# A change to a kernel

A Trainium2 kernel in raw Bass. Each change is traced through the code before it is run; then its result is given, and at the end why.

## The inputs

From the reference program:

~~~python
D_MODEL = 2048
BATCH = 1
SEQ = 512
DEPTH = 1
DEC_BATCH = 1
DEC_SEQ = 32
PAST_LEN = 256
CHUNK = 64
N_META = 16
MIX_WIDTH = D_MODEL
HEAD_DIM = 128
ATTN_WIDTH = MIX_WIDTH // 2
CONV_WIDTH = MIX_WIDTH - ATTN_WIDTH
N_HEADS = ATTN_WIDTH // HEAD_DIM
CONV_GROUP = 128
CONV_K = 3
D_FF = ((8 * D_MODEL // 3 + 255) // 256) * 256
IN_WIDTH = 3 * ATTN_WIDTH + 3 * CONV_WIDTH
SPLITS = [ATTN_WIDTH, 2 * ATTN_WIDTH, 3 * ATTN_WIDTH, 3 * ATTN_WIDTH + CONV_WIDTH, 3 * ATTN_WIDTH + 2 * CONV_WIDTH]
Q_BLOCK = 128
EPS = 1e-6
SB_SCALE = HEAD_DIM ** -0.5
kernel_name = "hymba_stickbreak_shortconv_stream_step"
_drawn_inputs = setup_inputs
def setup_inputs(seed: int = 0) -> dict:
    key = jax.random.key(seed)
    ks = jax.random.split(key, 20)
    f32 = jnp.float32
    def nrm(k, shape, scale):
        return jax.random.normal(k, shape, f32) * scale
    def gain(k, shape):
        return 1.0 + 0.05 * jax.random.normal(k, shape, f32)
    return {
        "x_prompt": nrm(ks[0], (BATCH, SEQ, D_MODEL), 1.0),
        "x_sample": nrm(ks[1], (DEC_BATCH, DEC_SEQ, D_MODEL), 1.0),
        "cache_k": nrm(ks[2], (DEPTH, DEC_BATCH, PAST_LEN, N_HEADS, HEAD_DIM), 1.0),
        "cache_v": nrm(ks[3], (DEPTH, DEC_BATCH, PAST_LEN, N_HEADS, HEAD_DIM), 1.0),
        "state_conv": nrm(ks[4], (DEPTH, DEC_BATCH, CONV_K - 1, CONV_WIDTH), 1.0),
        "meta": nrm(ks[5], (N_META, D_MODEL), 1.0),
        "w_in": nrm(ks[6], (DEPTH, D_MODEL, IN_WIDTH), D_MODEL ** -0.5),
        "w_out": nrm(ks[7], (DEPTH, MIX_WIDTH, D_MODEL), MIX_WIDTH ** -0.5),
        "conv_w": nrm(ks[8], (DEPTH, CONV_K, CONV_WIDTH), CONV_K ** -0.5),
        "g_pre_mix": gain(ks[9], (DEPTH, D_MODEL)),
        "g_post_mix": gain(ks[10], (DEPTH, D_MODEL)),
        "g_attn_out": gain(ks[11], (DEPTH, ATTN_WIDTH)),
        "g_conv_out": gain(ks[12], (DEPTH, CONV_WIDTH)),
        "g_pre_ffn": gain(ks[13], (DEPTH, D_MODEL)),
        "g_post_ffn": gain(ks[14], (DEPTH, D_MODEL)),
        "w_gate": nrm(ks[15], (DEPTH, D_MODEL, D_FF), D_MODEL ** -0.5),
        "w_up": nrm(ks[16], (DEPTH, D_MODEL, D_FF), D_MODEL ** -0.5),
        "w_down": nrm(ks[17], (DEPTH, D_FF, D_MODEL), D_FF ** -0.5),
    }
def setup_inputs(seed=0):
    import zlib
    import numpy as np
    out = dict(_drawn_inputs(seed))
    spreads = {}
    factors = {}
    for name, (base, spread) in spreads.items():
        noise = np.random.default_rng([zlib.crc32(name.encode()), seed]).standard_normal(out[name].shape)
        drawn = base * np.exp(spread * noise) if base else spread * noise
        out[name] = __import__('jax').numpy.asarray(drawn.astype(out[name].dtype))
    for name, factor in factors.items():
        out[name] = (out[name] * factor).astype(out[name].dtype)
    return out
~~~

## The kernel

This version passes the check below. Parts that the changes do not touch are left out, as marked.

~~~python
from contextlib import ExitStack
import concourse.bass as bass
from concourse import mybir
F32 = mybir.dt.float32
F32R = mybir.dt.float32r
ALU = mybir.AluOpType
ACT = mybir.ActivationFunctionType
P = 128
EPS = 1e-6
def build_layer(nc, x_prompt, x_sample, cache_k, cache_v, state_conv, meta, w_in, w_out, conv_w,
                g_pre_mix, g_post_mix, g_attn_out, g_conv_out, g_pre_ffn, g_post_ffn,
                w_gate, w_up, w_down,
# ... lines 13 to 27 left out
    DFF = w_gate.shape[2]
# ... lines 29 to 42 left out
    KH = KC // 2
    TH = (T - NMETA) // 2
    TL = 2 * TH
    FF = DFF // P
    STEPS = FF
    RING_T = 4
    B11, B21, T2, T3, T1, T4, B22 = range(7)
    A11, A12, S2, S3, S1, A22, S4 = range(7)
# ... lines 51 to 55 left out
    assert 2 * sum(KBS) == FF and KH == 8 and TL == T - NMETA and max(KBS) == 4
# ... lines 57 to 72 left out
    with ExitStack() as ctx:
# ... lines 74 to 77 left out
        def sem(name):
            return ctx.enter_context(nc.semaphore(name))
# ... lines 80 to 84 left out
        resid = misc[:, :].rearrange("p (c t) -> p c t", c=KC)
# ... lines 86 to 123 left out
        XS_AT = {A11: 0, A12: 2, S2: 1, S3: 3, S1: 4, A22: 5, S4: 6}
        xs = [sb_at(f"xs{x}", 17408 * XS_AT[x], [P, 2, KH, TH], F32R) for x in range(7)]
        s2_raw = sb_at("s2_raw", 69632, [P, KH, TH])
        s1_raw = sb_at("s1_raw", 112640, [P, KH, TH])
        second_panel = sb_at("second_panel", 104448, [P, KH, 2 * P])
        panels = [sb_at("panel0", 121856, [P, KH, 2 * P]), sb_at("panel1", 173056, [P, KH, 2 * P]),
                  sb_at("panel2", 181248, [P, KH, 2 * P])]
        t2_raw = sb_at("t2_raw", 130048, [P, KH, P])
        m1, u2, m7 = ([sb_at(f"{name}_{odd}", (at, at_odd)[odd], [P, TH]) for odd in range(2)]
                      for name, at, at_odd in (("m1", 134144, 171264), ("u2", 135232, 209024), ("m7", 170176, 136320)))
        t_hi = sb_at("t_hi", 137408, [P, RING_T, KH * P], F32R)
        t_lo = sb_at("t_lo", 153792, [P, RING_T, KH * P], F32R)
        h2_sq = [sb_at(f"h2_sq{t}", (0, 52224)[t], [P, KC, TH]) for t in range(2)]
        gate = sb_at("gate", 189440, [P, 4, TH])
        hid = sb_at("hid", 193792, [P, 7, TH])
# ... lines 139 to 141 left out
        HID_OF = {A11: 1, A12: 2, S2: 5, S3: 0, S1: 4, A22: 3, S4: 6}
        xd = sb_at("xd", 0, [P, XD, 2, max(KBS), TH], F32R)
        y_parts = [sb_at("y_left", 104448, [P, KH, TL]), sb_at("y_right", 189440, [P, KH, TL])]
# ... lines 145 to 151 left out
        def y_of(c):
            return y_parts[c // KH][:, c % KH, :]
        ff_scr = [nc.dram_tensor(f"ff_{part}_scr", (P, 7, FF // 2, TH), F32, kind="Internal").ap()
# ... lines 155 to 176 left out
        x_loaded = [[sem(f"x_loaded{j}_{h}") for h in range(3)] for j in range(QB + 1)]
# ... lines 178 to 236 left out
        bank_b_clear = sem("bank_b_clear")
        c_scaled = sem("c_scaled")
        u_ends = sem("u_ends")
        conv_step = sem("conv_step")
        ulast_turned = sem("ulast_turned")
        ulast_copied = sem("ulast_copied")
        conv_stored = sem("conv_stored")
        mix_hi = sem("mix_hi")
        mix_late = sem("mix_late")
        mix_split = [sem("mix_split0"), sem("mix_split1")]
        h_loaded = sem("h_loaded")
        scaled = sem("scaled")
        h2_made = sem("h2_made")
        h2_stored = sem("h2_stored")
        h2_squared = sem("h2_squared")
        out_copied = sem("out_copied")
# ... lines 253 to 258 stand in the diff
        second_loaded = sem("second_loaded")
        t_made = sem("t_made")
        tile_hi = sem("tile_hi")
        tile_lo = sem("tile_lo")
        product_done = sem("product_done")
        m1_copied = sem("m1_copied")
        u2_copied = sem("u2_copied")
        m7_copied = sem("m7_copied")
        c11_made = sem("c11_made")
        c22_made = sem("c22_made")
        c21_made = sem("c21_made")
        silu_made = sem("silu_made")
        c12_up = sem("c12_up")
        hid_made = sem("hid_made")
        hid_summed = sem("hid_summed")
        hid_rounded = sem("hid_rounded")
        hid_split = sem("hid_split")
        hid_stored = sem("hid_stored")
# ... lines 277 to 319 left out
        def rest_of_weights(phase, k, engine=nc.vector):
            t = tile_no(phase, k)
            engine.wait_ge(hi_ready, t + 1)
            engine.tensor_tensor(w_lo[:, k % SLOTS, :], raw_slot(k),
                                 w_hi[:, k % SLOTS, :].bitcast(F32), ALU.subtract).then_inc(lo_ready, 1)
# ... lines 325 to 341 left out
        LAST = STEPS - 1
        first_pair = [sum(KBS[:b]) for b in range(len(KBS) + 1)]
        PRE = 4
        def products_by(step, q):
            if step == 1 and q <= B21:
                return q + 3
            return 7 * step + q + (3 if step == 0 and q > B21 else 1)
        def ring(step, q):
            return 7 * step + q - (2 if step == 0 else PRE)
        def step_of(i):
            return (0, i + 2) if i < 5 else divmod(i + PRE, 7)
        def tokens_of(t):
            return slice(NMETA + t * TH, NMETA + (t + 1) * TH)
# ... lines 355 to 362 left out
        def tile_shape(step):
            return (KH, P) if step < STEPS else (KBS[(step - STEPS) // NQ], 2 * P)
# ... lines 365 to 376 left out
        def raw_tile(i):
            step, q = step_of(i)
            if q == T2:
                return t2_of(step)
            half, n = {B11: (0, 0), T1: (0, 0), T3: (0, 1), B21: (1, 0), T4: (1, 0), B22: (1, 1)}[q]
# ... lines 382 to 384 left out
        def step_bank(step, letter):
            return ps[:, 4 * (step % 2) + "acb".index(letter), 0:TH]
        def quarter(buf, t, n):
            return buf[:, ((1, 2), (0, 3))[t][n], :]
# ... lines 389 to 394 left out
        def _(sp):
            xp = x_prompt[0]
            def load_x(h):
                f = slice(x_parts[h] * P, x_parts[h + 1] * P)
                sp.dma_start(x_tok[0][0:NMETA, f], meta[:, f]).then_inc(x_loaded[0][h], 16)
                sp.dma_start(x_tok[0][NMETA:P, f], xp[0:P - NMETA, f]).then_inc(x_loaded[0][h], 16)
                for j in range(1, QB):
                    sp.dma_start(x_tok[j][:, f], xp[j * P - NMETA:(j + 1) * P - NMETA, f])\
                      .then_inc(x_loaded[j][h], 16)
                sp.dma_start(x_tok[QB][0:TAIL, f], xp[SEQ - TAIL:SEQ, f]).then_inc(x_loaded[QB][h], 16)
                sp.dma_start(x_tok[QB][TAIL:TAIL + TS, f], x_sample[0][:, f]).then_inc(x_loaded[QB][h], 16)
            def load(phase, k, src):
                t = tile_no(phase, k)
                if not known(t) or t >= 2:
                    sp.wait_ge(lo_ready, t - 1)
                dst = raw_slot(k).rearrange("p (k n) -> p k n", k=src.shape[-2])
                sp.dma_start(dst, src).then_inc(w_loaded[k % 2], 16)
# ... lines 412 to 431 left out
            for j in range(QB + 1):
                sp.wait_ge(x_loaded[j][2], 32 if j in (0, QB) else 16)
            for c in range(KC):
                if c in (8, 12):
                    load_first(c // 4)
                sp.wait_ge(h_left, c + 1)
                sp.wait_ge(h_right, c + 1)
                sp.dma_start(h_scr[:, c, :], h_ring[:, c % RING, :]).then_inc(h_stored[c % RING], 16)
# ... lines 440 to 452 left out
            sp.wait_ge(mixed, HEADS + GROUPS)
            sp.wait_ge(conv_stored, 32)
            sp.wait_ge(k_stored, 48 * HEADS)
            for j in range(2):
                sp.wait_ge(v_stored[j], 48 * HEADS // 2)
            for j in range(RING):
                sp.wait_ge(h_stored[j], 16 * (KC // RING))
            sp.dma_start(resid, h_scr).then_inc(h_loaded, 16)
# ... lines 461 to 464 left out
            def load_panel(step, half):
                _, loaded, _ = panel_of(step, half)
                if step < STEPS:
                    src = gate_up[step % 2][:, KH * half:KH * (half + 1), step // 2 * 2 * P:(step // 2 + 1) * 2 * P]
                else:
                    b, m = (step - STEPS) // NQ, (step - STEPS) % NQ
                    src = w_down_v[:, half, first_pair[b]:first_pair[b + 1], 4 * P * m:4 * P * (m + 1)]
                sp.dma_start(panel_view(step, half), src).then_inc(loaded, 16)
            sp.wait_ge(n1_ready, HEADS + GROUPS)
            load_panel(0, 0)
            sp.wait_ge(lo_ready, T_FF)
            load_panel(0, 1)
            def store_hidden(j):
                sp.wait_ge(hid_split, j + 1)
                for part, src in enumerate((hid_hi, hid_lo)):
                    sp.dma_start(ff_scr[part][:, :, j, :], src[:, :, :].bitcast(F32)).then_inc(hid_stored, 16)
            for step in range(1, ALL):
                if step == 1:
                    sp.wait_ge(tile_lo, ring(0, T1) + 1)
                elif step > 2:
                    sp.wait_ge(tile_lo, ring(step - 2, B22) + 1)
# ... lines 486 to 496 stand in the diff
                    sp.dma_start(h2_back[:, :, :], h_scr[:, :, LATE]).then_inc(h2_back_loaded, 16)
            for u in range(UNITS):
                g, j = u // (QB + 1), u % (QB + 1)
                n, f = rows_of(j), slice(4 * P * g, 4 * P * (g + 1))
                sp.wait_ge(y_made, u + 1)
                out = y_prompt[0][j * P:(j + 1) * P, f] if j < QB else y_sample[0][:, f]
                sp.dma_start(out, y_tok[0:n, j, f]).then_inc(y_stored, 16)
            sp.wait_ge(y_stored, 16 * UNITS)
        @block.tensor
        def _(pe):
            acts = (act_hi, act_lo)
            halves_of_tile = (list(range(TK // 2)), list(range(TK // 2, TK)))
            def chunk(phase, k, no, points, late=False):
                if not known(no) or no >= 2:
                    pe.wait_ge(chunk_copied, no - 1)
                out = (acc_late if late or phase[0] != PAIR_T else acc)[(k // 2) % 2]
# ... lines 513 to 734 left out
            def out_sums(t):
                for part, (x, added_up) in enumerate(((buf_g[:, tokens_of(t)], (sq_added, (KC - 1) * (t + 1))),
# ... lines 737 to 769 left out
            def pre_product(k):
                step, q = k // 2, k % 2
                pe.wait_ge(lo_ready, T_OUT + 4 * KC + k + 1)
                pe.wait_ge(xs_lo, 3 if q else 2)
                pe.wait_ge(out_copied, 2 * KC)
                hi, lo = (w[:, k, :].rearrange("p (k n) -> p k n", k=TK) for w in (w_hi, w_lo))
                for c in range(KH):
                    for w, part in ((hi, 0), (hi, 1), (lo, 0)):
                        mm = nc.tensor.matmul(step_bank(step, "ac"[q]), w[:, c, :], xs[q][:, part, c, :],
                                              start=c == 0 and w is hi and part == 0, stop=c == KH - 1 and w is lo,
# ... lines 780 to 795 left out
            def product(out, i, x, begins, ends):
                hi, lo = tile_of(t_hi, i), tile_of(t_lo, i)
                for k in range(KH):
                    for w, part in ((hi, 0), (hi, 1), (lo, 0)):
                        mm = nc.tensor.matmul(out, w[:, k, :], xs[x][:, part, k, :],
                                              start=begins and k == 0 and w is hi and part == 0,
                                              stop=k == KH - 1 and w is lo, skip_group_check=True)
                mm.then_inc(product_done, 1)
            xs_needed = {A11: 1, A12: 3, S2: 5, S3: 6, S1: 7, A22: 4, S4: 8}
            for step in range(STEPS):
                j = step // 2
                for q in range(7):
                    if step < 2 and q <= B21:
                        continue
                    i = ring(step, q)
                    pe.wait_ge(tile_lo, i + 1)
                    if step == 0:
                        pe.wait_ge(xs_lo, xs_needed[q])
                    if q == B11 and step >= 2:
                        pe.wait_ge(*((silu_made, 4 * j), (c12_up, j))[step % 2])
                    if q == B21 and step >= 2:
                        pe.wait_ge(c11_made, step - 1)
                    if q == T2:
# ... lines 819 to 823 left out
                    if q == T4:
                        pe.wait_ge(m7_copied, step + 1)
                    if q == B22:
                        pe.wait_ge(c22_made, step + 1)
                    product(step_bank(step, "acababa"[q]), i, q, q in (B11, B21, T3), True)
            for d in range(DSTEPS):
                b, m = d // NQ, d % NQ
                for q in range(7):
                    i = ring(STEPS + d, q)
# ... lines 833 to 836 left out
                    if d == 0:
                        if q == B11:
                            pe.wait_ge(silu_made, 4 * (STEPS // 2))
                        if q == B21:
                            pe.wait_ge(c21_made, STEPS - 1)
                        if q == T3:
                            pe.wait_ge(c12_up, STEPS // 2)
# ... lines 844 to 846 left out
                    in_y = {B11: 7 * (d - 1), B21: 7 * (d - 1) + 2, T2: 7 * d + 1, T3: 7 * (d - 1) + 6,
                            T1: 7 * d + 3, T4: 7 * d + 4, B22: 7 * d + 5}[q]
# ... lines 849 to 852 left out
                    for n in range(2):
                        for k in range(KBS[b]):
                            for w, part in ((hi, 0), (hi, 1), (lo, 0)):
                                mm = nc.tensor.matmul(out[:, n, :], w[:, k, n * P:(n + 1) * P], xd[:, slot, part, k, :],
                                                      start=q in (B11, B21, T3) and k == 0 and w is hi and part == 0,
# ... lines 858 to 895 left out
        def _(act):
# ... lines 897 to 913 left out
            def make_rstd(r):
                act.wait_ge(ms_ready, r + 1)
                if r:
                    out = rstd[:, tokens_of((r - 1) // 2)]
# ... lines 918 to 1091 left out
            def mix_high(c):
                act.wait_ge(first_used, 3 * end)
                act.wait_ge(mixed, c + 1)
                nc.scalar.copy(mx_hi[0][:, c, :], wide_c[:, c, tokens_of(0)]).then_inc(mix_hi, 1)
            def mix_high_late(g):
                act.wait_ge(chunk_done, 3 * end)
                nc.scalar.copy(mx_hi[1][:, 4 * g:4 * g + 4, :], wide_c[:, 4 * g:4 * g + 4, tokens_of(1)])\
# ... lines 1099 to 1117 left out
            def x_block(c0, n, t):
                return resid[:, c0:c0 + n, tokens_of(t)]
            def x_high(x, src, *ready, k=0, n=KH):
                act.wait_ge(*ready)
                nc.scalar.copy(xs[x][:, 0, k:k + n, :], src).then_inc(xs_hi, 1)
            def square_stream(t, g):
                act.wait_ge(h2_made, 4 * t + g + 1)
                h = x_block(4 * g, 4, t)
                A(h2_sq[t][:, 4 * g:4 * g + 4, :], h, ACT.Square).then_inc(h2_squared, 1)
                act.dma_start(h_scr[:, 4 * g:4 * g + 4, tokens_of(t)], h).then_inc(h2_stored, 16)
            act.wait_ge(mixed, end)
            for e in range(2 * KC):
# ... lines 1130 to 1149 left out
                if e == KC + 11:
                    x_high(A11, x_block(0, KH // 2, 0), x_normed, 2, n=KH // 2)
                if e == KC + 12:
                    x_high(A11, x_block(KH // 2, KH // 2, 0), x_normed, 2, k=KH // 2, n=KH // 2)
                if e == KC + 13:
                    x_high(A12, x_block(KH, KH, 0), x_normed, 4)
            for ahead in range(4 * KC + LEAD, OUT_T):
                round_weights((4, ahead // 4, T_OUT), ahead % 4)
            def tile_high(i):
# ... lines 1159 to 1161 left out
                if q in (B11, B21):
                    act.wait_ge(*panel_of(step, q)[1:])
                elif q != B22:
                    act.wait_ge(t_made, 4 * step + {T1: 1, T2: 2, T3: 3, T4: 4}[q])
# ... lines 1166 to 1170 left out
            tile_high(ring(0, T2))
            make_rstd(4)
            act.wait_ge(product_done, PRE)
            x_high(A22, x_block(KH, KH, 1), x_normed, 8)
            x_high(S2, s2_raw[:, :, :], s_made, 2)
# ... lines 1176 to 1178 left out
            def finish_gate(step, j):
                silu(quarter(gate, 1, 0), (c21_made, step + 1))
                act.wait_ge(product_done, products_by(step, B22))
                A(quarter(gate, 0, 1), step_bank(step, "a"), ACT.Silu).then_inc(silu_made, 1)
            def copy_out(out, step, q, letter, made):
                act.wait_ge(product_done, products_by(step, q))
                if step >= 2:
                    if step % 2:
                        act.wait_ge(hid_made, step // 2)
                    else:
                        act.wait_ge({B11: c11_made, T2: c21_made, T3: c22_made}[q], step - 1)
                A(out[step % 2][:, :], step_bank(step, letter), ACT.Copy).then_inc(made, 1)
            def round_hidden(j):
                act.wait_ge(hid_summed, 4 * (j + 1))
                if j:
                    act.wait_ge(hid_stored, 32 * j)
                nc.scalar.copy(hid_hi[:, :, :], hid[:, :, :]).then_inc(hid_rounded, 1)
            def load_hidden(i):
                b, q = i // 7, i % 7
                act.wait_ge(hid_stored, 32 * first_pair[b + 1])
# ... lines 1199 to 1202 left out
            def load_hidden_after(step, q):
                first = []
                if step == LAST:
                    first = {0: (0, 1), 1: (2, 3), 2: (4, 5), 3: (6,)}.get(q, ())
                elif step == STEPS + 1 and 0 <= q < 5:
                    first = (7 + q,)
                for i in first:
                    act.wait_ge(product_done, 7 * LAST + i // 2 + 1)
                    load_hidden(i)
                d = step - STEPS
                if d >= 0 and d % NQ == NQ - 1 and 0 <= q < 7:
                    i = d // NQ * 7 + q + XD
                    if i < 7 * len(KBS):
                        act.wait_ge(product_done, 7 * step + q + 1)
                        load_hidden(i)
            for step in range(STEPS):
                is_gate, j = step % 2 == 0, step // 2
                if not is_gate:
# ... lines 1221 to 1231 stand in the diff
                if not is_gate and j:
                    round_hidden(j - 1)
                copy_out(u2, step, T2, "a", u2_copied)
                tile_high(ring(step, B22))
                load_hidden_after(step, 2)
# ... lines 1237 to 1243 stand in the diff
                load_hidden_after(step, 3)
                if step:
                    tile_high(ring(step + 1, B21))
                if is_gate:
                    silu(quarter(gate, 0, 0), (c11_made, step + 1))
                    silu(quarter(gate, 1, 1), (c22_made, step + 1))
                tile_high(ring(step + 1, T2))
            def scale_chunk(c):
                A(y_of(c), y_of(c), ACT.Copy, scale=cols[:, C_POSTFFN + c:C_POSTFFN + c + 1]).then_inc(y_scaled, 1)
            def square_chunks(d, n):
                for c in (4 * (d % NQ) + 2 * n, 4 * (d % NQ) + 2 * n + 1):
                    act.wait_ge(y_added, 7 * d + 6 + n)
                    square_row(y_of(c), y_sq[c % 2][:, :], y_squared, y_sq_added, c)
                    act.wait_ge(y_squared, c + 1)
                    scale_chunk(c)
            for d in range(DSTEPS):
# ... lines 1260 to 1266 stand in the diff
                    else:
                        load_hidden_after(STEPS + d, q - 4)
                    if d > DSTEPS - NQ and q in (4, 6):
                        square_chunks(d - 1, q // 2 - 2)
            last = y_parts[1][:, LASTC - KH:, :]
            tokens = [slice(t * TH, (t + 1) * TH) for t in range(2)]
            load_log_table(3)
            act.wait_ge(y_added, 7 * DSTEPS - 2)
            A(y_sq_last[:, 2:4, tokens[1]], last[:, 2:4, tokens[1]], ACT.Square).then_inc(last_squared, 1)
            for c in (LASTC, LASTC + 1):
                act.wait_ge(y_added, 7 * DSTEPS - 1)
                square_row(y_of(c), y_sq[c % 2][:, :], y_squared, y_sq_added, c)
                act.wait_ge(y_squared, c + 1)
                scale_chunk(c)
            act.wait_ge(y_added, 7 * DSTEPS)
            A(y_sq_last[:, 2:4, tokens[0]], last[:, 2:4, tokens[0]], ACT.Square).then_inc(last_squared, 1)
# ... lines 1283 to 1299 left out
        def _(dve):
# ... lines 1301 to 1305 left out
            def copy_chunk(no, par, out, scale=None):
                dve.wait_ge(chunk_done, no + 1)
                if out is qT:
                    ins = V.scalar_tensor_tensor(out=in_halves(out[:, LATE]), in0=acc_late[par],
                                                 scalar=1.0 if scale is None else scale,
                                                 in1=in_halves(rstd[:, LATE]), op0=ALU.mult, op1=ALU.mult)
                else:
                    ins = V.tensor_tensor(in_halves(out[:, 0:T]), acc[par], in_halves(rstd[:, :]), ALU.mult)
                ins.then_inc(chunk_copied, 1)
            def mix(n, src, at_col):
                dve.wait_ge(norm_ready, n + 1)
                out = wide_c[:, bass.ds(n, 1), LATE].rearrange("p c t -> p (c t)")
                V.scalar_tensor_tensor(out=out, in0=src[:, LATE], scalar=column(at_col), in1=buf_e[:, LATE],
                                       op0=ALU.mult, op1=ALU.mult).then_inc(mixed, 1)
            def rest_of_squares(n):
                dve.wait_ge(sq_hi_ready, n + 1)
                V.tensor_tensor(sq_lo, buf_e[:, NMETA:TP], sq_hi.bitcast(F32), ALU.subtract)\
# ... lines 1323 to 1332 left out
            def softplus_rest(a):
                dve.wait_ge(sp_hi_ready, a + 1)
                V.tensor_tensor(sp_lo, relu, sp_hi.bitcast(F32), ALU.subtract).then_inc(sp_split, 1)
# ... lines 1336 to 1339 left out
            def conv(g):
                dve.wait_ge(u_ends, g + 1)
                taps = [column(g + C_CONVW + GROUPS * j) for j in range(3)]
                for j in range(3):
                    if j:
                        dve.wait_ge(conv_step, 4 * g + j)
                    for to, n, at_u in ((0, TP, 0), (TP, TS, TP + 2)):
                        x = uext[:, at_u + j:at_u + j + n]
                        if j == 0:
                            last = V.tensor_scalar(vT[:, to:to + n], x, taps[0], None, ALU.mult)
                        else:
                            last = V.scalar_tensor_tensor(out=vT[:, to:to + n], in0=x, scalar=taps[j],
                                                          in1=vT[:, to:to + n], op0=ALU.mult, op1=ALU.add)
                    last.then_inc(conv_step, 1)
                dve.wait_ge(conv_step, 4 * g + 3)
                V.tensor_tensor(vT[:, LATE], vT[:, LATE], qT[:, LATE], ALU.mult).then_inc(conv_step, 1)
            def conv_input(no, par, g):
                dve.wait_ge(chunk_done, no + 1)
                dve.wait_ge(c_scaled, g + 1)
                V.tensor_tensor(uext[:, 2:2 + HALF], acc[par][:, 0, :], kT[:, 0:HALF], ALU.mult)
                V.tensor_tensor(uext[:, 2 + HALF:2 + TP], acc[par][:, 1, 0:TP - HALF], kT[:, HALF:TP],
                                ALU.mult)
                V.tensor_tensor(uext[:, 4 + TP:4 + T], acc[par][:, 1, TP - HALF:HALF], kT[:, TP:T],
                                ALU.mult).then_inc(chunk_copied, 1)
# ... lines 1364 to 1382 left out
            for c in range(KC):
# ... lines 1384 to 1387 left out
                V.scalar_tensor_tensor(out=act_lo[:, c, :], in0=h_ring[:, s, :], scalar=column(C_PREMIX + c),
                                       in1=act_hi[:, c, :].bitcast(F32), op0=ALU.mult,
                                       op1=ALU.subtract).then_inc(x_ready, 1)
# ... lines 1391 to 1393 left out
            def diagonals():
# ... lines 1395 to 1398 left out
                for j in range(QB + 1):
                    n = P if j < QB else TAIL + TS
                    ins = V.tensor_scalar(buf_e[0:n, j * P:j * P + n], ident[0:n, 0:n],
                                          sq_sums[0:n, 0, j:j + 1], None, ALU.mult)
# ... lines 1403 to 1446 left out
            def group(p, u, i, first_pair=False):
                last, g, no = HEADS - 1, i - HEADS, 3 * i
                begins = first_pair and u == 0
                for s in range(6):
# ... lines 1451 to 1469 left out
                    if s == 3:
                        copy_chunk(no + 1, (3 * u + 1) % 2, kT)
                        dve.wait_ge(chunk_copied, no + 2)
                        V.tensor_tensor(kT[:, 0:T], kT[:, 0:T], rstd[:, :], ALU.mult).then_inc(c_scaled, 1)
# ... lines 1474 to 1492 left out
            def mix_rest(c):
# ... lines 1494 to 1496 left out
                V.tensor_tensor(mx_lo[0][:, (c + 1) % KC, :], wide_c[:, c, tokens_of(0)], mx_hi[0][:, c, :].bitcast(F32),
                                ALU.subtract).then_inc(mix_split[1], 1)
            def mix_rest_late(g):
                dve.wait_ge(mix_hi, KC + g + 1)
                for c, n in ((4 * g, 4),) if g < 3 else ((12, 3), (15, 1)):
                    at = (c + 1) % KC
                    last = V.tensor_tensor(mx_lo[1][:, at:at + n, :], wide_c[:, c:c + n, tokens_of(1)],
                                           mx_hi[1][:, c:c + n, :].bitcast(F32), ALU.subtract)
# ... lines 1505 to 1516 left out
            def scale_mix(t, g):
# ... lines 1518 to 1520 left out
                mix_out = wide_c[:, 4 * g:4 * g + 4, tokens_of(t)]
                V.tensor_tensor(mix_out, mix_out, rstd[:, tokens_of(t)].unsqueeze(1).broadcast_to([P, 4, TH]), ALU.mult)\
                    .then_inc(scaled, 1)
            def add_mix(t, g):
                dve.wait_ge(scaled, 4 * t + g + 1)
                h = resid[:, 4 * g:4 * g + 4, tokens_of(t)]
                V.tensor_tensor(h, h, wide_c[:, 4 * g:4 * g + 4, tokens_of(t)], ALU.add).then_inc(h2_made, 1)
# ... lines 1528 to 1532 left out
            def normalize(t, c0, n):
                for c in range(c0, c0 + n):
                    x = resid[:, c, tokens_of(t)]
                    last = V.scalar_tensor_tensor(out=x, in0=x, scalar=column(c + C_PREFFN), in1=rstd[:, tokens_of(t)],
                                                  op0=ALU.mult, op1=ALU.mult)
                last.then_inc(x_normed, 1)
            def x_rest(x, made, block, k=0, n=KH):
                dve.wait_ge(xs_hi, made)
                V.tensor_tensor(xs[x][:, 1, k:k + n, :], block, xs[x][:, 0, k:k + n, :].bitcast(F32), ALU.subtract)\
                    .then_inc(xs_lo, 1)
            def x_block(c0, t, k=0, n=KH):
                return resid[:, c0 + k:c0 + k + n, tokens_of(t)]
            for e in range(2 * KC):
# ... lines 1546 to 1553 left out
                V.tensor_scalar(wide_c[:, n, tokens_of(t)], ps[:, n % 4, 0:TH], column(n + C_POSTMIX), None, ALU.mult)\
# ... lines 1555 to 1574 left out
                if e == KC + 12:
                    x_rest(A11, 1, x_block(0, 0, 0, KH // 2), n=KH // 2)
                if e == KC + 13:
                    x_rest(A11, 2, x_block(0, 0, KH // 2, KH // 2), k=KH // 2, n=KH // 2)
                if e == KC + 14:
                    x_rest(A12, 3, x_block(KH, 0))
            for ahead in range(4 * KC + LEAD, OUT_T):
                rest_of_weights((4, ahead // 4, T_OUT), ahead % 4)
            def tile_rest(i):
                dve.wait_ge(tile_hi, i + 1)
                V.tensor_tensor(tile_of(t_lo, i), raw_tile(i), tile_of(t_hi, i).bitcast(F32), ALU.subtract)\
                    .then_inc(tile_lo, 1)
            def combine(step, q):
# ... lines 1588 to 1592 left out
                if q == T2:
                    dve.wait_ge(*panel_of(step, 1)[1:])
                    dve.wait_ge(t_made, 4 * step + 1)
                if q == T4:
                    dve.wait_ge(t_made, 4 * step + 2)
                out, x, y = {T1: (b11, b12, b11), T2: (t2, b22, b11), T3: (b12, b22, b12), T4: (b21, b21, t2)}[q]
                V.tensor_tensor(out, x, y, ALU.subtract).then_inc(t_made, 1)
            a11, a21 = (x_block(0, t) for t in range(2))
            a12, a22 = (x_block(KH, t) for t in range(2))
            for g in range(-1, 4):
                if g + 1 < 4:
                    scale_mix(1, g + 1)
                if g >= 0:
                    add_mix(1, g)
            combine(0, T1)
            combine(0, T2)
            combine(0, T3)
            tile_rest(ring(0, T2))
            dve.wait_ge(rstd_ready, 5)
            dve.wait_ge(h2_stored, 16 * 8)
            for c in range(0, KC, 4):
                normalize(1, c, 4)
            dve.wait_ge(x_normed, 8)
            V.tensor_tensor(s1_raw[:, :, :], a21, a22, ALU.add).then_inc(s_made, 1)
            dve.wait_ge(product_done, PRE)
# ... lines 1618 to 1626 stand in the diff
                dve.wait_ge(product_done, products_by(step, B21))
                dve.wait_ge(m1_copied, step + 1)
                if step >= 2 and step % 2 == 0:
                    dve.wait_ge(hid_made, step // 2)
                V.tensor_tensor(sum_of(step, m1, 0, 0), step_bank(step, "c"), m1[step % 2][:, :], ALU.add)\
                    .then_inc(c11_made, 1)
            def c22(step):
                dve.wait_ge(product_done, products_by(step, T1))
                dve.wait_ge(m7_copied, step + 1)
                V.tensor_tensor(sum_of(step, m7, 1, 1), step_bank(step, "a"), m7[step % 2][:, :], ALU.add)\
                    .then_inc(c22_made, 1)
            def c21(step):
                dve.wait_ge(product_done, products_by(step, T4))
                dve.wait_ge(u2_copied, step + 1)
                V.tensor_tensor(sum_of(step, u2, 1, 0), step_bank(step, "b"), u2[step % 2][:, :], ALU.add)\
                    .then_inc(c21_made, 1)
# ... lines 1643 to 1654 stand in the diff
            d21, d11, d12, d22, s1, s2, s4 = (hid[:, h, :] for h in range(7))
            def hidden_sums(j):
                dve.wait_ge(hid_made, j + 1)
                V.tensor_tensor(s1, d21, d22, ALU.add).then_inc(hid_summed, 1)
                dve.wait_ge(hid_summed, 4 * j + 1)
                V.tensor_tensor(d21, d11, d21, ALU.subtract).then_inc(hid_summed, 1)
            def more_hidden_sums(j):
                V.tensor_tensor(s2, s1, d11, ALU.subtract).then_inc(hid_summed, 1)
                dve.wait_ge(hid_summed, 4 * j + 3)
                V.tensor_tensor(s4, d12, s2, ALU.subtract).then_inc(hid_summed, 1)
            def hidden_rest(j):
                dve.wait_ge(hid_rounded, j + 1)
                V.tensor_tensor(hid_lo[:, :, :], hid[:, :, :], hid_hi[:, :, :].bitcast(F32), ALU.subtract)\
                    .then_inc(hid_split, 1)
            for step in range(STEPS):
                after_up = step % 2 == 0 and step > 0
                tile_rest(ring(step, T3))
                combine(step, T4)
                if after_up:
                    times_gate(step - 1)
                if step == 0:
                    x_rest(S3, 6, a21)
                if step % 2 and step > 1:
                    hidden_sums(step // 2 - 1)
                tile_rest(ring(step, T1))
                if step % 2 and step > 1:
                    more_hidden_sums(step // 2 - 1)
                if step == 0:
                    x_rest(S1, 7, s1_raw[:, :, :])
                if after_up:
                    times_gate_rest(step - 1)
                tile_rest(ring(step, T4))
                if step:
                    c11(step)
                if step % 2 and step > 1:
                    hidden_rest(step // 2 - 1)
                tile_rest(ring(step, B22))
                if step == 0:
                    x_rest(S4, 8, a12)
                    dve.wait_ge(xs_lo, 8)
                    c11(step)
                if step:
                    tile_rest(ring(step + 1, B11))
                combine(step + 1, T1)
                c22(step)
                combine(step + 1, T2)
                if step:
                    tile_rest(ring(step + 1, B21))
                c21(step)
                combine(step + 1, T3)
                tile_rest(ring(step + 1, T2))
            def take_down(d, q):
                t, n, before = {B11: (0, 0, None), B21: (0, 0, B11), T2: (1, 0, None), T3: (1, 1, None),
                                T1: (1, 1, T3), T4: (1, 0, T2), B22: (0, 1, None)}[q]
                c = 4 * (d % NQ) + 2 * n
                y = y_parts[c // KH][:, c % KH:c % KH + 2, t * TH:(t + 1) * TH]
                dve.wait_ge(product_done, 7 * (STEPS + d) + q + 1)
                if d == KH // 4 and q == B11:
                    dve.wait_ge(hid_stored, 32 * (FF // 2))
                if before is not None:
                    dve.wait_ge(y_added, 7 * d + before + 1)
                elif d >= NQ:
                    dve.wait_ge(y_added, 7 * (d - NQ) + 7)
                if before is None and d < NQ:
                    V.tensor_copy(y, down_banks(d, q)).then_inc(y_added, 1)
                else:
                    V.tensor_tensor(y, down_banks(d, q), y, ALU.add).then_inc(y_added, 1)
            for d in range(DSTEPS):
                step = STEPS + d
                more = step + 1 < ALL
                if d:
                    take_down(d - 1, B22)
                if d == DSTEPS - 1:
                    dve.wait_ge(y_added, 7 * d)
                    V.memset(ps[:, 0, 0:QB + 1], 0.0).then_inc(sums_clear, 1)
                tile_rest(ring(step, T3))
# ... lines 1731 to 1750 stand in the diff
                take_down(d, T1)
                if more:
                    combine(step + 1, T2)
                    tile_rest(ring(step + 1, B21))
                take_down(d, T4)
                if more:
                    combine(step + 1, T3)
                    tile_rest(ring(step + 1, T2))
            take_down(DSTEPS - 1, B22)
            dve.wait_ge(last_squared, 2)
            V.tensor_tensor(y_sq_last[:, 3, :], y_sq_last[:, 2, :], y_sq_last[:, 3, :], ALU.add).then_inc(last_added, 1)
            dve.wait_ge(rstd_ready, 6)
            for u in range(UNITS):
                g, j = u // (QB + 1), u % (QB + 1)
                n, f = rows_of(j), slice(4 * P * g, 4 * P * (g + 1))
                dve.wait_ge(h_copied, u + 1)
                dve.wait_ge(y_turned, u + 1)
                V.scalar_tensor_tensor(out=y_tok[0:n, j, f], in0=turned_bank(u, 1)[0:n, :], scalar=rstd_tok[0:n, j:j + 1],
                                       in1=y_tok[0:n, j, f], op0=ALU.mult, op1=ALU.add).then_inc(y_made, 1)
# ... lines 1770 to 1778 left out
        def _(pool):
            G = nc.gpsimd
            G.memset(neg1, -1.0).then_inc(const_ready, 1)
            G.memset(ident[:, :], 0.0).then_inc(pool_step, 1)
            pool.wait_ge(pool_step, 1)
            G.affine_select(out=ident[:, :], in_=ident[:, :], compare_op=ALU.not_equal, fill=1.0, base=0,
                            pattern=[[-1, P]], channel_multiplier=1).then_inc(const_ready, 1)
            pool.wait_ge(const_ready, 3)
            G.affine_select(out=tri_r[:, :], in_=neg1, compare_op=ALU.is_ge, fill=0.0, base=0,
# ... lines 1788 to 1791 left out
            def mask(buf, made, ready, heads):
                pool.wait_ge(x_squared, 2 * (QB + 1))
                pool.wait_ge(made, heads)
                for at_z, n, first in ((0, P, NMETA), (B1, P, 0), (B3, P, 0), (B2, P, 0), (BTT, TAIL, 0),
                                       (BNN, TS, 0)):
                    x = buf[0:n, at_z:at_z + n]
                    last = G.affine_select(out=x, in_=x, compare_op=ALU.is_gt, fill=0.0, base=first,
                                           pattern=[[1, n]], channel_multiplier=-1)
                last.then_inc(ready, 1)
            for heads in range(1, HEADS + 1):
                mask(relu, sp_made, sp_ready, heads)
                mask(soft, w_made, w_ready, heads)
            for c in range(TK):
                pool.wait_ge(mix_hi, c + 1)
                G.tensor_tensor(mx_lo[0][:, c + 1, :], wide_c[:, c, tokens_of(0)], mx_hi[0][:, c, :].bitcast(F32),
                                ALU.subtract).then_inc(mix_split[0], 1)
            for t in range(2):
                for c in range(KC - 1):
                    total, square = buf_g[:, tokens_of(t)], squares[c % 2][:, t * TH:(t + 1) * TH]
                    pool.wait_ge(sq_made, KC * t + c + 1)
                    if c == 0:
                        ins = G.tensor_copy(total, square)
                    else:
# ... lines 1815 to 1820 stand in the diff
        "g_pre_mix", "g_post_mix", "g_attn_out", "g_conv_out", "g_pre_ffn", "g_post_ffn",
        "w_gate", "w_up", "w_down"]
def kernel(**inputs):
    import numpy as _np
    import concourse.bacc as _bacc
    from concourse import mybir as _mybir
    from concourse.bass_utils import run_bass_kernel_spmd as _run
    arrays = {f"in_{n}_dram": _np.ascontiguousarray(inputs[n]) for n in _INS}
    nc = _bacc.Bacc("TRN2", target_bir_lowering=False, num_devices=1)
    args = [nc.dram_tensor(n, a.shape, _mybir.dt.from_np(a.dtype), kind="ExternalInput").ap()
            for n, a in arrays.items()]
    _, seq, d = inputs["x_prompt"].shape
    _, ts, _ = inputs["x_sample"].shape
    tp = inputs["meta"].shape[0] + seq
    depth, _, _, heads, hd = inputs["cache_k"].shape
    state = inputs["state_conv"].shape
# ... lines 1837 to 1844 left out
~~~

## The check

Each version is built for the chip and then run in the instruction-level simulator with its race detector on. The run must end, and the outputs must be finite and agree with the reference within bounds. A version can fail by a data race, a semaphore race, a deadlock, NaN or inf, wrong values, a read of memory that it has not written, or a refusal by the build. The simulator fills memory that was never written with NaN and refuses most reads of bytes that still belong to an earlier tile.

## Change 1, to the kernel above

~~~diff
--- before.py
+++ after.py
@@ -253,6 +253,7 @@
         h2_summed = sem("h2_summed")
         x_normed = sem("x_normed")
         s_made = sem("s_made")
+        s_pool = sem("s_pool")
         xs_hi = sem("xs_hi")
         xs_lo = sem("xs_lo")
         panel_loaded = [sem(f"panel_loaded{j}") for j in range(3)]
@@ -486,11 +487,13 @@
                 load_panel(step, 0)
                 if step == 1:
                     sp.wait_ge(xs_lo, 6)
-                    sp.wait_ge(s_made, 4)
+                    sp.wait_ge(s_pool, 2)
                 else:
                     sp.wait_ge(tile_lo, ring(step - 1, T1) + 1)
+                if step == LAST + 3:
+                    store_hidden(FF // 2 - 1)
                 load_panel(step, 1)
-                if step > 3 and step % 2 == 0 and step // 2 - 2 < FF // 2:
+                if step > 3 and step % 2 == 0 and step // 2 - 2 < FF // 2 - 1:
                     store_hidden(step // 2 - 2)
                 if step == ALL - NQ + 1:
                     sp.wait_ge(product_done, 7 * (ALL - NQ))
@@ -1221,11 +1224,12 @@
                     finish_gate(step - 1, j)
                 tile_high(ring(step, T3))
                 if step == 0:
-                    x_high(S3, x_block(0, KH, 1), s_made, 3)
+                    x_high(S3, x_block(0, KH, 1), s_pool, 1)
                 copy_out(m1, step, B11, "a", m1_copied)
                 tile_high(ring(step, T1))
                 if step == 0:
-                    x_high(S1, s1_raw[:, :, :], s_made, 4)
+                    act.wait_ge(xs_lo, 5)
+                    x_high(S1, s1_raw[:, :, :], s_pool, 2)
                 load_hidden_after(step, 0)
                 tile_high(ring(step, T4))
                 load_hidden_after(step, 1)
@@ -1237,7 +1241,7 @@
                 if step == 0:
                     act.wait_ge(tile_lo, ring(0, B22) + 1)
                     act.wait_ge(xs_lo, 7)
-                    x_high(S4, x_block(KH, KH, 0), s_made, 4)
+                    x_high(S4, x_block(KH, KH, 0), s_pool, 2)
                 copy_out(m7, step, T3, "b", m7_copied)
                 if step:
                     tile_high(ring(step + 1, B11))
@@ -1260,7 +1264,7 @@
                 for q in range(3, 10):
                     if STEPS + d + q // 7 < ALL:
                         tile_high(ring(STEPS + d, q))
-                    if d == 1 and q == 4:
+                    if d == 0 and q == 8:
                         round_hidden(FF // 2 - 1)
                     if q == 3:
                         load_hidden_after(STEPS + d - 1, 6)
@@ -1618,9 +1622,7 @@
             dve.wait_ge(s_made, 1)
             V.tensor_tensor(s2_raw[:, :, :], s1_raw[:, :, :], a11, ALU.subtract).then_inc(s_made, 1)
             x_rest(A22, 4, a22)
-            V.tensor_tensor(a21, a11, a21, ALU.subtract).then_inc(s_made, 1)
             x_rest(S2, 5, s2_raw[:, :, :])
-            V.tensor_tensor(a12, a12, s2_raw[:, :, :], ALU.subtract).then_inc(s_made, 1)
             def sum_of(step, up, t, n):
                 return up[1][:, :] if step % 2 else quarter(gate, t, n)
             def c11(step):
@@ -1643,12 +1645,16 @@
             def times_gate(step):
                 dve.wait_ge(product_done, products_by(step, B22))
                 dve.wait_ge(silu_made, 4 * (step // 2 + 1))
-                if step > 1:
+                if 1 < step < LAST:
                     dve.wait_ge(hid_stored, 32 * (step // 2))
-                V.tensor_tensor(quarter(hid, 0, 1), step_bank(step, "a"), quarter(gate, 0, 1), ALU.mult)\
-                    .then_inc(c12_up, 1)
+                out = quarter(gate if step == LAST else hid, 0, 1)
+                V.tensor_tensor(out, step_bank(step, "a"), quarter(gate, 0, 1), ALU.mult).then_inc(c12_up, 1)
             def times_gate_rest(step):
                 dve.wait_ge(c21_made, step + 1)
+                if step == LAST:
+                    dve.wait_ge(hid_stored, 32 * (step // 2))
+                    dve.wait_ge(c12_up, FF // 2)
+                    V.tensor_copy(quarter(hid, 0, 1), quarter(gate, 0, 1))
                 V.tensor_tensor(quarter(hid, 0, 0), m1[1][:, :], quarter(gate, 0, 0), ALU.mult)
                 V.tensor_tensor(quarter(hid, 1, 1), m7[1][:, :], quarter(gate, 1, 1), ALU.mult)
                 V.tensor_tensor(quarter(hid, 1, 0), u2[1][:, :], quarter(gate, 1, 0), ALU.mult).then_inc(hid_made, 1)
@@ -1731,20 +1737,20 @@
                 combine(step, T4)
                 if d == 0:
                     times_gate(LAST)
-                if d == 1:
-                    hidden_sums(FF // 2 - 1)
-                    more_hidden_sums(FF // 2 - 1)
                 take_down(d, B11)
                 tile_rest(ring(step, T1))
+                take_down(d, B21)
+                tile_rest(ring(step, T4))
+                if d == 1:
+                    hidden_rest(FF // 2 - 1)
+                take_down(d, T2)
+                tile_rest(ring(step, B22))
                 if d == 0:
                     times_gate_rest(LAST)
-                take_down(d, B21)
-                tile_rest(ring(step, T4))
-                take_down(d, T2)
-                tile_rest(ring(step, B22))
-                if d == 1:
-                    hidden_rest(FF // 2 - 1)
+                    hidden_sums(FF // 2 - 1)
                 take_down(d, T3)
+                if d == 0:
+                    more_hidden_sums(FF // 2 - 1)
                 if more:
                     tile_rest(ring(step + 1, B11))
                     combine(step + 1, T1)
@@ -1815,6 +1821,11 @@
                         pool.wait_ge(sq_added, (KC - 1) * t + c)
                         ins = G.tensor_tensor(total, total, square, ALU.add)
                     ins.then_inc(sq_added, 1)
+            (a11, a21), (a12, _) = ([resid[:, c0:c0 + KH, tokens_of(t)] for t in range(2)] for c0 in (0, KH))
+            pool.wait_ge(s_made, 1)
+            G.tensor_tensor(a21, a11, a21, ALU.subtract).then_inc(s_pool, 1)
+            pool.wait_ge(s_made, 2)
+            G.tensor_tensor(a12, a12, s2_raw[:, :, :], ALU.subtract).then_inc(s_pool, 1)
             for c in range(LASTC + 2):
                 add_square(pool, y_sq_sum[:, :], y_sq[c % 2][:, :], y_squared, y_sq_added, c)
 _INS = ["x_prompt", "x_sample", "cache_k", "cache_v", "state_conv", "meta", "w_in", "w_out", "conv_w",
~~~

### Trace

1. The diff, hunk by hunk.
- New semaphore `s_pool`.
- SP: at step 1, `load_panel(1, 1)` waits `s_pool >= 2` instead of `s_made >= 4`. The last `store_hidden` moves from step LAST+3 after `load_panel(step, 1)` to just before it.
- ACT step 0: `x_high(S3)` waits `s_pool` 1. `x_high(S1)` waits `xs_lo` 5 and `s_pool` 2.
- ACT: `x_high(S4)` waits `s_pool` 2.
- ACT down loop: the last `round_hidden` moves from d=1, q=4 to d=0, q=8.
- DVE: the two subtractions into `a21` and `a12` are removed, so `s_made` now ends at 2.
- DVE `times_gate(LAST)` writes `quarter(gate, 0, 1)` in place, without the `hid_stored` wait. `times_gate_rest(LAST)` waits `hid_stored` and `c12_up`, then copies gate into `hid`.
- DVE down loop: `times_gate_rest`, `hidden_sums`, `more_hidden_sums` and `hidden_rest` are reordered.
- Pool: the two subtractions, behind `s_made` 1 and 2, each incrementing `s_pool`.

2. Constants. D_FF = 5632, so FF = STEPS = 44, LAST = 43, FF//2 = 22, LAST+3 = 46. KH = 8, KC = 16. With T = 528 + 32 = 560, TH = (560 − 16)/2 = 272. This agrees with the `xs` stride 2·8·272·4 = 17408. PRE = 4.

3. Legality of the Pool operands. `resid` and `s2_raw` are fp32 SBUF tensors on all 128 partitions, with no PSUM operand. The unpacking gives `a11, a21` = `resid[:, 0:8, tokens_of(0/1)]` and `a12` = `resid[:, 8:16, tokens_of(0)]`, the same blocks as on DVE. No new memory is allocated. This closes.

4. Pool instruction 1: `G.tensor_tensor(a21, a11, a21, ALU.subtract)` behind `s_made >= 1`.
- The increment to 1 comes from `V.tensor_tensor(s1_raw, a21, a22, ALU.add)`, issued behind `dve.wait_ge(x_normed, 8)`. Both inputs are normalized, and the DVE read of `a21` has completed.
- The later readers are `x_high(S3)` behind `s_pool` 1, and `x_rest(S3, 6, a21)` behind `xs_hi` 6, which that copy raises.
- DVE's `s2_raw` subtraction reads `a11` concurrently, which is read against read. This closes.

5. Pool instruction 2: `G.tensor_tensor(a12, a12, s2_raw, ALU.subtract)` behind `s_made >= 2`. It overwrites `a12`. Are its earlier readers ordered?
- ACT `x_high(A12, ...)` reads it and raises `xs_hi` to 3. DVE `x_rest(A12, 3, x_block(KH, 0))` reads it and raises `xs_lo` to 3.
- Before the `s2_raw` subtraction DVE executes `dve.wait_ge(product_done, PRE)`. The four `pre_product` trips include q = 1 with `pe.wait_ge(xs_lo, 3)`. The line that increments `product_done` there is left out, but `products_by` counts these four first.
- So `x_rest(A12)` completes, then PE, then DVE, then `s_made` 2, then Pool. This closes.
- The two Pool instructions touch disjoint bytes.

6. Does `s_pool` have an unambiguous meaning? Only Pool increments it, twice. The Trainium skill, GPSIMD Engine Reference, says each Q7 core handles instructions in FIFO order and an instruction completes when all eight cores finish. So the value 1 belongs to the first instruction.

7. Overwrites of `s2_raw` (bytes 69632 to 78336).
- `xs[S1]` sits at 17408·4 = 69632, so `x_high(S1)` overwrites `s2_raw`.
- Its readers are `x_high(S2)`, `x_rest(S2, 5)` and Pool instruction 2. `xs_lo >= 5` covers `x_rest(S2)`, which waited on `xs_hi` 5 for the ACT copy. `s_pool >= 2` covers Pool.
- `s1_raw` is complete because `s_pool` 2 follows `s_made` 2. Both new waits are needed and present.
- SP keeps `xs_lo >= 6`, and `s_pool` 2 replaces `s_made` 4 with the same event. `x_high(S4)` reads `a12` behind `s_pool` 2.
- The only printed `s_made` waits left are 1 and 2.

8. Deadlock through Pool? Pool reaches the new waits after the `sq_added` loop, whose producers come earlier. The `add_square` loop after it needs late events only. `xs_lo` 5 needs `xs_hi` 5, issued on ACT before the step loop. No cycle is visible.

9. `times_gate(43)` at d=0.
- It waits `silu_made >= 88`, all four silus of j=21, then writes `gate[:, 2]` in place from PSUM bank 4.
- `c12_up` reaches 22 here, and `times_gate_rest(43)` waits `c12_up >= 22` before its copy, so the read-after-write is closed.
- `hid_stored >= 672` covers stores 0 to 20. Store 20 is issued at SP step 44 (44//2 − 2 = 20 < 21). It followed `hid_split` 21, so the reads of `hid` by `round_hidden(20)` and `hidden_rest(20)` are finished.
- The copy writes `hid[:, 2]`, and its three neighbours write `hid[:, 1]`, `hid[:, 3]` and `hid[:, 0]`, which are disjoint.
- The copy carries no increment. The unsignalled neighbours rely on the same trailing `hid_made` increment. The Trainium skill, PSUM — Partial Sum Buffer, states that the VectorE queue is strict FIFO, and an engine-attached increment fires on completion.

10. Counts and cycles around d=0 and d=1.
- DVE d=0: `hidden_sums(21)` raises `hid_summed` to 85 and 86. `take_down(0, T3)` follows, then `more_hidden_sums(21)` raises it to 87 and 88.
- Its `s2` subtraction reads `s1`, waited on at 85, and `d11`, which is unchanged.
- ACT d=0, q=8: `tile_high(ring(44, 8))`, which is B21 of step 45, then `round_hidden(21)` waits `hid_summed` 88 and `hid_stored` 672.
- `take_down(0, T3)` needs `product_done >= 312`, which needs, of the tiles, only those of step 44 that ACT issued earlier. No cycle forms.
- `load_panel(45, 1)` needs `tile_lo` for ring(44, T1), which DVE produces before the new waits. Store 20 at step 44 needs only step 43 work.
- `hidden_rest(21)` at d=1 waits `hid_rounded` 22, which ACT already gave at d=0.
- SP step 46 waits for ring(44, B22), loads panel 0, waits for ring(45, T1), then `store_hidden(21)` waits `hid_split` 22.
- DVE reaches that point after `take_down(1, B21)` and `tile_rest(ring(45, T4))`, which need panels of step 45 only.

11. Does `y_right` (189440, over `gate` and `hid`) clash? The first write is `take_down(2, B11)`, behind `hid_stored >= 704`. At d=0, c is 0 or 2, which lies in `y_left`. Store 21 is issued exactly once, at step 46, since the old condition now excludes it. So 704 is reached, and the total is unchanged. The lines placing `hid_hi` and `hid_lo` are left out. The waits inside `tile_high` and the down-phase PE loop are partly left out too.

12. Weighing. No printed line shows an unordered access, a cycle or a wrong operand. The riskiest new access is Pool's overwrite of `a12`, closed by `dve.wait_ge(product_done, PRE)` ahead of `s_made` 2. Next is the unsignalled copy into `hid[:, 2]`, closed by `hid_stored` 672 before it and `hid_made` 22 after it. The forecast is a pass.

Verdict before the run: it passes the check (chance of passing: 77 in 100).

### Result

The version passed the check. It also gave the right result on a Trainium2 chip.

## Why change 1 passed

A near version failed with a data race:

~~~text
RaceCondition: Single-core race (core 0)
WRITE(xs4_74) without proper synchronization with prior op READ(s2_raw_77) which is DVE instruction #586, but this WRITE is only synchronized with DVE instructions through #584.
Prior Instruction I-25037 : DVE TensorTensor wait:S[xs_hi]>=5 out=[dt.float32r@xs2_72_set+2176:[[4352, 128], [1, 2176]]] in=[dt.float32@s2_raw_77_set:[[2176, 128], [1, 2176]], dt.float32@xs2_72_set:[[4352, 128], [1, 2176]]] op=AluOpType.subtract  update:S[xs_lo]++1
Current Instruction I-21684 : ACT TensorCopy wait:S[s_pool]>=2 out=[dt.float32r@xs4_74_set:[[4352, 128], [1, 2176]]] in=[dt.float32@s1_raw_78_set:[[2176, 128], [1, 2176]]]  update:S[xs_hi]++1
~~~

From that version to this one (the hunks that bear on the fault; 4 others are left out):

~~~diff
--- before.py
+++ after.py
@@ -1227,4 +1229,5 @@
                 tile_high(ring(step, T1))
                 if step == 0:
+                    act.wait_ge(xs_lo, 5)
                     x_high(S1, s1_raw[:, :, :], s_pool, 2)
                 load_hidden_after(step, 0)
~~~

`xs[S1]` and `s2_raw` both start at byte 69632 (17408·4), so `x_high(S1, s1_raw[:, :, :], ...)` overwrites the 8704 bytes of `s2_raw`. The rule comes from the code's layout and the message: that write needs a wait covering every earlier reader of those bytes.

There are three readers: ACT's `x_high(S2)`, DVE's `x_rest(S2, 5, s2_raw[:, :, :])` and the subtraction into `a12`. In the earlier kernel that subtraction followed `x_rest(S2)` on DVE and raised `s_made` to 4, so one wait on `s_made` covered all three. On Pool it waits only for `s_made >= 2`, so `s_pool >= 2` no longer covers `x_rest(S2)`.

`act.wait_ge(xs_lo, 5)` restores the order. The fifth `xs_lo` increment sits on `x_rest(S2)`, after two for A11 and one each for A12 and A22. That instruction itself waits for `xs_hi >= 5`, raised by `x_high(S2)`.

The near version lacks this line, and its message names the pair. The ACT copy I-21684 writes `xs4_74` behind `s_pool >= 2` only, while I-25037, DVE instruction #586, reads `s2_raw_77`. The write was synchronized only through #584, likely the subtraction that raises `s_made` to 2. No chip run of the near version is shown, so harm there is not run, but an early write would corrupt the low part of `xs[S2]`.

The trace in hindsight. Step 7 decided it: it found the overlap at 69632, listed the three readers and called both waits needed. Step 12 ranked the `a12` overwrite and the `hid` copy as riskiest and left out the overwrite of `s2_raw`, which is where the near version broke. Step 5 rested on the left-out `product_done` increment, step 8 on "No cycle is visible", and steps 10 and 11 on left-out waits and on `NQ`. The pass settles these for the check. Step 9 inferred VectorE completion order from a FIFO queue. The race detector accepted it, and the chip gave the right result.

To carry over. When an instruction that raises a semaphore moves to another engine, list what the old wait also covered through earlier instructions on the old engine. Check that each such reader, above all one of aliased bytes about to be overwritten, is still covered by a wait.
